# A change to a kernel

A Trainium2 kernel in Tile. Each change is traced through the code before it is run; then its result is given, and at the end why.

## The inputs

From the reference program:

~~~python
D_MODEL = 1024
BATCH = 1
SEQ = 256
DEPTH = 2
D_MIX = D_MODEL
HEAD_DIM = 64
RWKV_WIDTH = D_MIX // 2
RWKV_HEADS = RWKV_WIDTH // HEAD_DIM
MOBA_WIDTH = D_MIX - RWKV_WIDTH
MOBA_HEADS = MOBA_WIDTH // HEAD_DIM
DECAY_LORA = 64
ICLR_LORA = 64
GATE_LORA = 128
RWKV_PROJ = 3 * RWKV_WIDTH + DECAY_LORA + ICLR_LORA + GATE_LORA
MOBA_PROJ = 3 * MOBA_WIDTH
D_PROJ = RWKV_PROJ + MOBA_PROJ
LNX_EPS = 64e-5
MOBA_BLOCK = 256
MOBA_TOPK = 3
MOBA_Q_CHUNK = 16
REL_BUCKETS = 32
REL_MAX_DISTANCE = 1024
MEM_LEN = 256
XATTN_HEADS = 4
XATTN_HEAD_DIM = D_MODEL // XATTN_HEADS
D_FF = ((8 * D_MODEL // 3 + 127) // 128) * 128
FFN_RES_WEIGHT = 0.5
NORM_EPS = 1e-6
kernel_name = "hybrid_rwkv7_moba_macaron"
_drawn_inputs = setup_inputs
def setup_inputs(seed: int = 0) -> dict:
    key = jax.random.key(seed)
    ks = iter(jax.random.split(key, 40))
    f32 = jnp.float32
    def nrm(shape, scale):
        return scale * jax.random.normal(next(ks), shape, f32)
    def dense(fan_in, fan_out):
        return nrm((DEPTH, fan_in, fan_out), fan_in ** -0.5)
    def gain(n):
        return 1.0 + nrm((DEPTH, n), 0.02)
    W = RWKV_WIDTH
    return {
        "x": nrm((BATCH, SEQ, D_MODEL), 1.0),
        "mem": nrm((BATCH, MEM_LEN, D_MODEL), 1.0),
        "rel_bias": nrm((MOBA_HEADS, REL_BUCKETS), 0.5),
        "final_norm_g": 1.0 + nrm((D_MODEL,), 0.02),
        "ffn1_norm_g": gain(D_MODEL),
        "ffn1_w_in": dense(D_MODEL, 2 * D_FF),
        "ffn1_w_out": dense(D_FF, D_MODEL),
        "mix_norm_g": gain(D_MODEL),
        "w_mix_in": dense(D_MODEL, D_PROJ),
        "w_mix_out": dense(D_MIX, D_MODEL),
        "rwkv_mu": jax.random.uniform(next(ks), (DEPTH, RWKV_PROJ), f32),
        "rwkv_w0": jnp.linspace(-6.0, -1.0, W, dtype=f32)[None, :] + nrm((DEPTH, W), 0.1),
        "rwkv_w_up": nrm((DEPTH, DECAY_LORA, W), 0.5 * DECAY_LORA ** -0.5),
        "rwkv_a0": nrm((DEPTH, W), 0.1),
        "rwkv_a_up": dense(ICLR_LORA, W),
        "rwkv_g_up": dense(GATE_LORA, W),
        "rwkv_k_k": 0.85 + nrm((DEPTH, W), 0.02),
        "rwkv_k_a": 1.0 + nrm((DEPTH, W), 0.02),
        "rwkv_r_k": nrm((DEPTH, RWKV_HEADS, HEAD_DIM), 0.1),
        "rwkv_ln_g": gain(W),
        "rwkv_ln_b": nrm((DEPTH, W), 0.02),
        "xattn_norm_g": gain(D_MODEL),
        "mem_norm_g": gain(D_MODEL),
        "xattn_w_q": dense(D_MODEL, D_MODEL),
        "xattn_w_kv": dense(D_MODEL, 2 * D_MODEL),
        "xattn_w_o": dense(D_MODEL, D_MODEL),
        "ffn2_norm_g": gain(D_MODEL),
        "ffn2_w_in": dense(D_MODEL, 2 * D_FF),
        "ffn2_w_out": dense(D_FF, D_MODEL),
    }
def setup_inputs(seed=0):
    import zlib
    import numpy as np
    out = dict(_drawn_inputs(seed))
    spreads = {}
    factors = {'final_norm_g': 3.007,
     'ffn1_norm_g': 4.018,
     'rwkv_w_up': 2.992,
     'rwkv_a0': 2.693,
     'rwkv_k_k': 8.0,
     'rwkv_k_a': 4.998,
     'rwkv_ln_g': 5.605,
     'rwkv_ln_b': 5.243,
     'xattn_norm_g': 8.0,
     'mem_norm_g': 8.0,
     'ffn2_norm_g': 5.361}
    for name, (base, spread) in spreads.items():
        noise = np.random.default_rng([zlib.crc32(name.encode()), seed]).standard_normal(out[name].shape)
        drawn = base * np.exp(spread * noise) if base else spread * noise
        out[name] = jnp.asarray(drawn.astype(out[name].dtype))
    for name, factor in factors.items():
        out[name] = (out[name] * factor).astype(out[name].dtype)
    return out
~~~

## The kernel

This version passes the check below. Parts that the changes do not touch are left out, as marked.

~~~python
import math
from itertools import islice
from contextlib import ExitStack, nullcontext
import concourse.bass as bass
import concourse.tile as tile
from concourse import mybir
FT = mybir.dt.float32
FR = mybir.dt.float32r
I32 = mybir.dt.int32
AF = mybir.ActivationFunctionType
OP = mybir.AluOpType
AX = mybir.AxisListType
D = 1024
S = 256
L = 2
DFF = 2816
NB = DFF // 256
KT = D // 128
CH = 64
NCH = S // CH
NORM_EPS = 1e-6
LNX_EPS = 64e-5
DECAY_C = math.exp(-0.5)
NEG = -1e30
XA, XBB, XY = 1.3, 0.0, 1.2
XI, XM, XC, XG = 1.0, 2.6, 1.2, 1.0
SQ = 3
AF_, AO = (7, 5), (3, 3)
HN, HM = 2, ("square", "scaled")
CU = {"b": 1, "ffn": 1, "out": 1, "tail": 2, "a": 2, "q": 2, "qk": 1, "v": 1, "w": 1}
RS = -0.5 * (3.0 / 8.0) ** 3
WB = 5
HEAP = {"e": 14, "xn": 4, "kv": 2, "sv": 2, "mo": 6, "ym": 2}
SMALL = {"k1": 6, "k2": 4, "k3": 2, "k4": 6, "n16": 4, "n1": 6, "nr": 4}
BANKS = {"acc": 4, "tr": 2, "pm": 2}
G_FFN1, G_MIX, G_XA, G_MEM, G_FFN2 = 0, 8, 16, 24, 32
P_MU, P_W0, P_A0, P_KK, P_KA, P_RK, P_LNG, P_LNB = 40, 54, 58, 62, 66, 70, 74, 78
NPAR = 82
C_ID, C_MB, C_MK, C_BO, C_IND, C_SCAN, C_EYE, C_PAR = 0, 128, 256, 384, 512, 514, 770, 1026
NCON = 1028
def body(tc, ctx, I, out):
    nc = tc.nc
    cons = ctx.enter_context(tc.tile_pool(name="cons", bufs=1))
    wp = ctx.enter_context(tc.tile_pool(name="wp", bufs=1))
    hp = ctx.enter_context(tc.tile_pool(name="hp", bufs=1))
    sp = ctx.enter_context(tc.tile_pool(name="sp", bufs=1))
    ps = ctx.enter_context(tc.tile_pool(name="ps", bufs=1, space=bass.MemoryType.PSUM))
    dr = ctx.enter_context(tc.tile_pool(name="dr", bufs=1, space=bass.MemoryType.DRAM))
    V = nc.vector
    A = nc.scalar
    count = [0]
    loads = []
    marks, hold = {}, []
    def nm(p):
        count[0] += 1
        return f"{p}{count[0]}"
    def H(shape, dt=FT, name="h", tag="e"):
        return hp.tile(shape, dt, name=nm(name), tag=tag, bufs=HEAP[tag])
    def SM(shape, dt=FT, name="s", tag="sm"):
        return sp.tile(shape, dt, name=nm(name), tag=tag, bufs=SMALL.get(tag, 8))
    def BANK(tag):
        return ps.tile([128, 512], FT, name=nm(tag), tag=tag, bufs=BANKS[tag])
    def tt(out_, a, b, op):
        return V.tensor_tensor(out=out_, in0=a, in1=b, op=op)
    def stt(out_, a, s, b, op0, op1):
        V.scalar_tensor_tensor(out_, a, s, b, op0=op0, op1=op1)
    def copy(out_, in_, **k):
        return A.activation(out_, in_, AF.Copy, **k)
    def split(hi, lo, src):
        c = copy(hi, src)
        tt(lo, src, hi.bitcast(FT), OP.subtract)
        return c.ins
    def in_two(z):
        return z[:, 0:256], z[:, 256:512]
    def after(ins):
        return tc.issue_after(ins[0]) if ins else nullcontext()
    def mm(o, a, b, start=True, stop=True):
        nc.tensor.matmul(o, a, b, start=start, stop=stop, skip_group_check=True)
    def mm3(o, a, b, first, last):
        mm(o, a[0], b[0], first, False)
        mm(o, a[0], b[1], False, False)
        mm(o, a[1], b[0], False, last)
    def load(src, cuts, heap=False):
        raw = wp.tile([128, 2048], FT, name=nm("raw"), tag="raw", bufs=2)
        loads.append(nc.sync.dma_start(raw, src).ins)
        halves, pieces = [], []
        for i in range(2):
            if heap:
                hi, lo = (H([128, 1024], FR, "wb") for _ in range(2))
            else:
                hi, lo = (wp.tile([128, 1024], FR, name=nm(t), tag=t, bufs=WB) for t in ("whi", "wlo"))
# ... lines 92 to 97 left out
    def unit(src, cuts, heap=False, behind=()):
        halves, pieces = preload.pop() if preload else load(src, cuts, heap)
        with ExitStack() as st:
            if hold and hold.pop():
                for m in HM:
                    st.enter_context(tc.issue_after(marks[m]))
            for i, z in enumerate(pieces):
                with after(behind if 2 * i >= len(pieces) else []):
                    split(*z)
        return halves
# ... lines 108 to 111 left out
        def square():
            if n == 1:
                stt(t, r, v, r, OP.mult, OP.mult)
            else:
                tt(t, r, r, OP.mult)
                tt(t, t, v, OP.mult)
# ... lines 118 to 123 left out
    x = [cons.tile([128, D], FT, name=f"x{t}") for t in range(2)]
    con = cons.tile([128, NCON], FT, name="con")
    par = cons.tile([128, L, NPAR], FT, name="par")
    nc.scalar.dma_start(par[:, 0, 0:8], I["params"][:, 0, 0:8])
    ident = con[:, C_ID:C_ID + 128]
    omu = cons.tile([128, L, 14], FT, name="omu")
    aux = cons.tile([128, L, 12], FT, name="aux")
    def aux_params():
        with tc.issue_after(loads[-1]):
            nc.sync.dma_start(con[:, 128:NCON], I["consts"][:, 128:NCON])
            nc.sync.dma_start(par[:, 0, 8:NPAR], I["params"][:, 0, 8:NPAR])
            nc.sync.dma_start(par[:, 1, :], I["params"][:, 1, :])
        V.tensor_scalar(omu, par[:, :, P_MU:P_MU + 14], -1.0, 1.0, op0=OP.mult, op1=OP.add)
        V.tensor_scalar(aux[:, :, 0:4], par[:, :, P_KK:P_KK + 4], -RS, None, op0=OP.mult)
        V.tensor_scalar(aux[:, :, 4:8], par[:, :, P_KA:P_KA + 4], -1.0, None, op0=OP.mult)
        V.tensor_scalar(aux[:, :, 8:12], par[:, :, P_LNG:P_LNG + 4], RS, None, op0=OP.mult)
    def norm_rows(xt):
        ss = SM([128, 2], name="ss", tag="n2")
        for n in range(2):
            junk = SM([128, 512], name="junk", tag="k2")
            marks["square"] = A.activation(junk, xt[:, n * 512:(n + 1) * 512], AF.Square, scale=1.0 / 32.0,
                                           accum_out=ss[:, n:n + 1]).ins
        v = SM([128, 1], name="v", tag="n1")
        V.tensor_scalar(v, ss[:, 0:1], ss[:, 1:2], NORM_EPS, op0=OP.add, op1=OP.add)
        return rsqrt(v, 1, "n1")
    def spread(rs):
        p = BANK("tr")
        for t, r in enumerate(rs):
            rb = SM([128, 128], name="rb", tag="k1")
            V.tensor_scalar(rb, r.to_broadcast([128, 128]), RS, None, op0=OP.mult)
            nc.tensor.transpose(p[:, t * 128:(t + 1) * 128], rb, ident)
        rT = H([128, S], name="rT", tag="mo")
        copy(rT, p[:, 0:S])
        return rT
    def norm_T(xt, t, put):
        r = norm_rows(xt)
        for n in range(2):
            xs = SM([128, 512], name="xs", tag="k2")
            marks["scaled"] = V.tensor_scalar(xs, xt[:, n * 512:(n + 1) * 512], r, RS, op0=OP.mult,
                                              op1=OP.mult).ins
            p = BANK("tr").rearrange("p (k t) -> p k t", k=4)
            for k in range(4):
                nc.tensor.transpose(p[:, k, :], xs[:, k * 128:(k + 1) * 128], ident)
            put(n, p)
    def XT(tag="xn"):
        return [H([128, 2, 2, S], FR, "xt", tag) for _ in range(4)]
    def tok(xT, k, t):
        return tuple(xT[k // 2][:, k % 2, i, t * 128:(t + 1) * 128] for i in range(2))
    def feat(xT, k):
        return tuple(xT[k // 2][:, k % 2, i, :] for i in range(2))
    def put_pair(xT, j, src):
        split(xT[j][:, :, 0, :], xT[j][:, :, 1, :], src)
    def normed(g):
# ... lines 177 to 181 left out
            def put(n, p):
                for k in range(4):
                    kk = 4 * n + k
                    hi, lo = tok(xT, kk, t)
                    with after(last[-1:]):
                        c = copy(hi, p[:, k, :], scale=g[:, kk:kk + 1]).ins
                    stt(lo, p[:, k, :], g[:, kk:kk + 1], hi.bitcast(FT), OP.mult, OP.subtract)
                    if pieces:
                        with after([c]):
                            last.append(split(*pieces[kk]))
# ... lines 192 to 194 left out
    def proj_b(xT, ws):
        ws = [tuple(a.rearrange("p (k n) -> p k n", k=2) for a in h) for h in ws]
        acc = []
        for t in range(2):
            acc.append(BANK("acc"))
            for k in range(KT):
                mm3(acc[t], tok(xT, k, t), tuple(a[:, k % 2, :] for a in ws[k // 2]),
                    k == 0, k == KT - 1)
            yield acc[t]
    ready = []
    def ahead(src, u):
        if u == 0:
            ready.clear()
        ready.extend(unit(src[u], CU["b"], True))
    def col_a(acc, xT, w):
        w = tuple(a.rearrange("p (k m) -> p k m", k=KT) for a in w)
        for k in range(KT):
            mm3(acc, tuple(a[:, k, :] for a in w), feat(xT, k), k == 0, k == KT - 1)
    def proj_a(xT, src, cuts):
        acc = BANK("acc").rearrange("p (c t) -> p c t", c=2)
        for c, w in enumerate(unit(src, cuts)):
            col_a(acc[:, c, :], xT, w)
        return acc
    def proj_out(lhs, src, nk, scale, post, following=None, split_tail=False):
        acc = [[BANK("acc") for _ in range(2)] for _ in range(2)]
        nu = nk // 2
        def do(w, k, t, n):
            mm3(acc[t][n], lhs(k, t), tuple(a[:, n * 512:(n + 1) * 512] for a in w),
                k == 0, k == nk - 1)
# ... lines 224 to 252 left out
    def run(gen):
        for _ in gen:
            pass
    def ffn(xT, w_in, w_out, post, following, early=None, first=None, scale=None):
        early = early or {}
        hT = [None] * (DFF // 256)
        def put_h(j, i, p):
            if hT[j] is None:
                hT[j] = H([128, 2, 2, S], FR, "hT")
            split(hT[j][:, i, 0, :], hT[j][:, i, 1, :], p)
# ... lines 263 to 271 left out
        for j in range(2, DFF // 128):
            sums = []
            for half_ in unit(w_in[j], CU["ffn"]):
                w = tuple(a.rearrange("p (k m) -> p k m", k=KT) for a in half_)
                acc = BANK("acc")
                for k in range(KT):
                    mm(acc, w[0][:, k, :], xT[k // 2][:, k % 2].rearrange("p i t -> p (i t)"),
                       k == 0, False)
                    mm(acc[:, 0:S], w[1][:, k, :], feat(xT, k)[0], False, k == KT - 1)
                z = SM([128, S], name="z", tag="k1")
                copy(z, acc[:, S:2 * S])
                tt(z, acc[:, 0:S], z, OP.add)
                if scale and not sums:
                    tt(z, z, scale[1], OP.mult)
                sums.append(z)
            A.activation(sums[0], sums[0], AF.Silu)
            tt(sums[0], sums[0], sums[1], OP.mult)
            put_h(j // 2, j % 2, sums[0])
            for f in early.get(j, ()):
                f()
        run(proj_out(lambda k, t: tok(hT, k, t), w_out, DFF // 128, scale[2] if scale else [0.5] * 2,
                     post, following))
    mems = []
    def mem_tokens():
        for t in range(2):
            mems.append(H([128, D], name="mem"))
            with tc.issue_after(loads[-1]):
                nc.sync.dma_start(mems[t], I["mem"][t])
        for n in range(2):
            mems.append(H([128, 4, S], name="memT"))
            with tc.issue_after(loads[-1]):
                nc.sync.dma_start(mems[2 + n], I["memt"][:, 4 * n:4 * n + 4, :])
    def mem_norm():
        rT = spread([norm_rows(mems[t]) for t in range(2)])
        for n in range(2):
            m = mems[2 + n]
            nc.gpsimd.tensor_tensor(out=m, in0=m, in1=rT[:, None, :].to_broadcast([128, 4, S]), op=OP.mult)
            for l in range(L):
                o = H([128, 4, S], name="memG")
                for k in range(4):
                    c = G_MEM + 4 * n + k
                    nc.gpsimd.tensor_scalar(o[:, k, :], m[:, k, :], par[:, l, c:c + 1], None, op0=OP.mult)
                nc.gpsimd.dma_start(scr_mem[l, n], o.rearrange("p c t -> p (c t)"))
    def mem_load(l):
        m = [H([128, 4, S], name="memT", tag="sv") for _ in range(2)]
        for n in range(2):
            nc.gpsimd.dma_start(m[n].rearrange("p c t -> p (c t)"), scr_mem[l, n])
        return m
    def mem_operand(m):
        mT = XT()
        for j in range(4):
            src = m[j // 2][:, 2 * (j % 2):2 * (j % 2) + 2, :]
            copy(mT[j][:, :, 0, :], src)
            marks["memory" if j else "first"] = tt(mT[j][:, :, 1, :], src, mT[j][:, :, 0, :].bitcast(FT), OP.subtract).ins
        return mT
    def xattn(l, xT, kTf, vx, post, following):
        v, vgen = vx
        kT = XT("e")
        for j in range(4):
            put_pair(kT, j, kTf[j // 2][:, 2 * (j % 2):2 * (j % 2) + 2, :])
        qT = XT("e")
        oT = [None] * 4
        P_ = {}
        def scores(h):
            put_pair(qT, h, proj_a(xT, I["w_q"][l, h], CU["q"]))
            s = BANK("pm").rearrange("p (t m) -> p t m", t=2)
            for t in range(2):
                for k in range(2):
                    mm3(s[:, t, :], tok(qT, 2 * h + k, t), feat(kT, 2 * h + k), k == 0, k == 1)
            m = SM([128, 2], name="m", tag="n2")
            V.tensor_reduce(m, s, axis=AX.X, op=OP.max)
            V.tensor_scalar(m, m, -1.0 / 16.0, None, op0=OP.mult)
            e = SM([128, 2, S], name="e", tag="k2")
            z = SM([128, 2], name="z", tag="n2")
            for t in range(2):
                A.activation(e[:, t, :], s[:, t, :], AF.Exp, bias=m[:, t:t + 1], scale=1.0 / 16.0,
                             accum_out=z[:, t:t + 1])
            V.reciprocal(z, z)
# ... lines 350 to 352 left out
        def mixv(h):
            e = P_[h]
            p = BANK("tr").rearrange("p (k t) -> p k t", k=2)
            for t in range(2):
                for k in range(2):
                    nc.tensor.transpose(p[:, k, t * 128:(t + 1) * 128],
                                        e[:, t, k * 128:(k + 1) * 128], ident)
            pT = tuple(SM([128, 2, S], FR, name="pT", tag="k2") for _ in range(2))
            split(pT[0], pT[1], p)
            o = BANK("pm").rearrange("p (c t) -> p c t", c=2)
            for c in range(2):
                for k in range(2):
                    c0 = (h % 2) * 256 + c * 128
                    mm3(o[:, c, :], tuple(v[h // 2][k][:, i, c0:c0 + 128] for i in range(2)),
                        tuple(a[:, k, :] for a in pT), k == 0, k == 1)
            oT[h] = H([128, 2, 2, S], FR, "oT", "xn")
            put_pair(oT, h, o)
        vgen()
        for h in range(4):
            scores(h)
            if h:
                mixv(h - 1)
        og = proj_out(lambda k, t: tok(oT, k, t), I["w_o"][l], KT, None, post, following)
        next(og)
        mixv(3)
        run(og)
    scr_t = dr.tile([8, 384], FT, name="scr_t")
    scr_b = dr.tile([128, 8 * 384], FT, name="scr_b")
    table = []
    def bias_load():
        oh = SM([32, S], name="oh", tag="k2")
        rel = SM([32, 8], name="rel", tag="n16")
        table.extend((rel, oh))
        with tc.issue_after(loads[-1]):
            nc.sync.dma_start(oh, I["onehot"])
            nc.sync.dma_start(rel, I["rel_t"])
    def moba_bias():
        rel, oh = table
        u = SM([8, 384], name="u", tag="k2")
        V.memset(u[:, 256:384], NEG)
        p = BANK("pm")
        mm(p[0:8, 0:S], rel, oh)
        copy(u[:, 0:S], p[0:8, 0:S], scale=8.0)
        nc.gpsimd.dma_start(scr_t, u)
        t = scr_t[:, :]
        nc.gpsimd.dma_start(scr_b, bass.AP(tensor=t.tensor, offset=t.offset, ap=[[0, 128], [1, 8 * 384]]))
    def moba(qT, kT, v, yT):
        scr = scr_b[:, :]
        cols = (slice(0, 128), slice(128, 384))
        probs, pTs = {}, {}
        def load_bias(p):
            if p < 4:
                bias[p] = SM([128, 2, S], name="bp", tag="k3")
                nc.gpsimd.dma_start(bias[p], bass.AP(
                    tensor=scr.tensor, offset=scr.offset + 2 * p * 384 + 127,
                    ap=[[8 * 384 - 1, 128], [384, 2], [1, S]]))
# ... lines 409 to 433 left out
        def turned(p):
            lg = probs.pop(p)
            q = [BANK("acc")[:, 0:384].rearrange("p (k t) -> p k t", k=3) for _ in range(2)]
            for e in range(2):
                for k in range(3):
                    nc.tensor.transpose(q[e][:, k, :], lg[e][:, k * 128:(k + 1) * 128], ident)
            pT = [SM([128, 3, 128], name="mpT", tag="k4") for _ in range(2)]
            for e in range(2):
                copy(pT[1 - e], q[1 - e])
            pTs[p] = pT
        def values(p):
            pT = pTs.pop(p)
            o = BANK("acc")
            for t in range(2):
                for k in range(t + 1):
                    for e in range(2):
                        h = 2 * p + e
                        mm(o[half(e), t * 128:(t + 1) * 128], v[k][:, h * 64:h * 64 + 64],
                           pT[e][:, t + k, :], k == 0, k == t)
            split(yT[0][:, p, :], yT[1][:, p, :], o[:, 0:S])
# ... lines 454 to 463 left out
    scr_mem = dr.tile([L, 2, 128, D], FT, name="scr_mem")
    UA = cons.tile([128, 16, 32], FT, name="UA")
    nc.gpsimd.memset(UA, 0.0)
    def half(e):
        return slice(e * 64, e * 64 + 64)
    def rwkv(l, xT, yT):
        P = lambda c, p: par[:, l, c + p:c + p + 1]
        X = lambda c, p: aux[:, l, c + p:c + p + 1]
        f2 = lambda z: z.rearrange("p c t -> p (c t)")
        ch = lambda z: z.rearrange("p c (n t) -> p c n t", n=NCH)
        ups = H([128, 1024], name="ups")
        nc.gpsimd.dma_start(ups, I["ups"][l])
        def shifted(u, dst):
            acc = proj_a(xT, I["w_mixa"][l, u], CU["a"])
            for c in range(2):
                ct = 2 * u + c
                copy(dst[:, c, :], acc[:, c, :], scale=omu[:, l, ct:ct + 1])
                stt(dst[:, c, 1:S], acc[:, c, 0:S - 1], P(P_MU, ct), dst[:, c, 1:S], OP.mult, OP.add)
        wa = SM([128, 2, S], name="wa", tag="k2")
        shifted(0, wa)
        A.activation(wa[0:64, 0, :], wa[0:64, 0, :], AF.Tanh)
        A.activation(wa[:, 1, :], wa[:, 1, :], AF.Sigmoid)
        k, r, v = (H([128, 4, S], name="rkv") for _ in range(3))
        shifted(1, k[:, 0:2])
        sg, a, g, G1 = (H([128, 4, S], name=n) for n in ("sg", "a", "g", "G1"))
        low = [[BANK(tag).rearrange("p (c t) -> p c t", c=2) for _ in range(2)] for tag in ("pm", "tr")]
        for p in range(4):
            for which in range(2):
                rr = half(which)
                mm(low[p // 2][which][:, p % 2, :], ups[rr, p * 128:(p + 1) * 128], wa[rr, 0, :])
        for p in range(4):
            for which in range(2):
                A.activation((sg, a)[which][:, p, :], low[p // 2][which][:, p % 2, :], AF.Sigmoid,
                             bias=P((P_W0, P_A0)[which], p))
        for j in range(2):
            ac = BANK("acc").rearrange("p (c t) -> p c t", c=2)
            for c in range(2):
                p = 2 * j + c
                mm(ac[:, c, :], ups[:, 512 + p * 128:512 + (p + 1) * 128], wa[:, 1, :])
            for c in range(2):
                V.tensor_scalar(G1[:, 2 * j + c, :], ac[:, c, :], X(8, 2 * j + c), None, op0=OP.mult)
            copy(g[:, 2 * j:2 * j + 2, :], ac)
        shifted(2, k[:, 2:4])
        kk = H([128, 4, S], name="kk")
        sq = H([128, 4, S], name="sq")
        for p in range(4):
            V.tensor_scalar(kk[:, p, :], k[:, p, :], X(0, p), None, op0=OP.mult)
        A.activation(sq, kk, AF.Square, scale=1.0 / RS)
        Lc = H([128, 4, S], name="Lc")
        for p in range(4):
            V.tensor_tensor_scan(Lc[:, p, :], con[:, C_SCAN:C_SCAN + S], sg[:, p, :], 0.0,
                                 op0=OP.mult, op1=OP.add)
        G = H([128, 4, NCH, 65], name="G")
        nc.gpsimd.memset(G[:, :, :, 0:1], 1.0)
        A.activation(G[:, :, :, 1:65], ch(Lc), AF.Exp, scale=-DECAY_C)
        Gi = H([128, 4, S], name="Gi")
        A.activation(Gi, Lc, AF.Exp, scale=DECAY_C)
        shifted(3, r[:, 0:2])
        pn = BANK("pm")
        for t in range(2):
            for p in range(4):
                mm(pn[:, t * 8 + 2 * p:t * 8 + 2 * p + 2], sq[:, p, t * 128:(t + 1) * 128],
                   con[:, C_IND:C_IND + 2])
        nv = SM([128, 16], name="nv", tag="n16")
        V.tensor_scalar(nv, pn[:, 0:16], 1e-24, None, op0=OP.max)
        rn = rsqrt(nv, 16, "n16")
        rb = H([128, 16, 64], name="rb")
        V.tensor_copy(rb, rn[:, :, None].to_broadcast([128, 16, 64]))
        km = H([128, 4, S], name="km")
        for p in range(4):
            A.activation(km[:, p, :], a[:, p, :], AF.Identity, bias=X(4, p), scale=P(P_KA, p))
        stt(f2(km), f2(km), 1.0, f2(k), OP.add, OP.mult)
        shifted(4, r[:, 2:4])
        for j in range(2):
            nb = BANK("tr").rearrange("p (c t) -> p c t", c=2)
            for c in range(2):
                for t in range(2):
                    s0 = t * 8 + 2 * (2 * j + c)
                    nc.tensor.transpose(nb[:, c, t * 128:(t + 1) * 128], rb[:, s0:s0 + 2, :], ident)
            tt(kk[:, 2 * j:2 * j + 2, :], nb, kk[:, 2 * j:2 * j + 2, :], OP.mult)
        stt(f2(a), f2(a), -1.0, f2(kk), OP.mult, OP.mult)
        shifted(5, v[:, 0:2])
        shifted(6, v[:, 2:4])
        pv = lambda z, cp: ch(z)[:, :, 2 * cp:2 * cp + 2, :].rearrange("p c n t -> p n c t")
        uc = lambda e: slice(e * 64, e * 64 + 64)
        dc = lambda e: slice((1 - e) * 64, (1 - e) * 64 + 64)
        BK = [H([128, 2, 4, 128], name="BK") for _ in range(2)]
        for cp in range(2):
            tt(BK[cp][:, :, :, 0:64], pv(a, cp), pv(Gi, cp), OP.mult)
            tt(BK[cp][:, :, :, 64:128], pv(km, cp), pv(Gi, cp), OP.mult)
        BV = km
        for p in range(4):
            stt(BV[:, p, :], r[:, p, :], P(P_RK, p), km[:, p, :], OP.mult, OP.mult)
        ZL = [[None, None] for _ in range(2)]
        for cp in range(2):
            Gp = lambda i: G[:, :, 2 * cp:2 * cp + 2, i:i + 64]
            two = lambda z: ch(z)[:, :, 2 * cp:2 * cp + 2, :]
            tt(two(kk), two(kk), Gp(0), OP.mult)
            tt(two(r), two(r), Gp(1), OP.mult)
            for e in range(2):
                hs = half(e)
                ZL[e][cp] = H([128, 2, 4, 128], name="ZL")
                copy(ZL[e][cp][hs, :, :, uc(e)], pv(kk, cp)[hs])
                copy(ZL[e][cp][hs, :, :, dc(e)], pv(r, cp)[hs])
        yield XA
        yield XBB
        XB = [H([128, 2, 4, 128], name="XB") for _ in range(2)]
        BT = [H([128, 2, 4, 128], name="BT") for _ in range(2)]
        quads = [slice(32 * b, 32 * b + 32) for b in range(4)]
        UD = SM([128, 16, 4, 4, 2], name="UD", tag="k2")
        for c in range(NCH):
            cp, cc = divmod(c, 2)
            pxs = [BANK(("pm", "tr")[cc]).rearrange("p (c t) -> p c t", c=4) for _ in range(2)]
            for p in range(4):
                for e in range(2):
                    hs = half(e)
                    for i in range(2):
                        mm(pxs[i][half(e ^ i), p, :], BK[cp][hs, cc, p, half(i)], ZL[e][cp][hs, cc, p, :])
            tt(XB[cp][:, cc], pxs[0], con[:, None, C_MB:C_MB + 128].to_broadcast([128, 4, 128]), OP.mult)
            for e in range(2):
                ho = half(1 - e)
                tt(ZL[e][cp][ho, cc], pxs[1][ho], con[ho, None, C_MK:C_MK + 128].to_broadcast([64, 4, 128]),
                   OP.mult)
            yield 2 * XY
            if cc:
                for b in range(4):
                    c0 = (b // 2) * 64 + (b % 2) * 32
                    z = XB[cp][quads[b], :, :, c0:c0 + 32]
                    copy(UD[quads[b], :, 2 * cp:2 * cp + 2].rearrange("p i n c b -> p (n c) b i"),
                         z.rearrange("p n c (b i) -> p (n c) b i", b=2))
                    r16 = slice(32 * b, 32 * b + 16)
                    nc.gpsimd.tensor_copy(UA[r16, cp * 8:cp * 8 + 8, 16:32],
                                          z[0:16, :, :, 16:32].rearrange("p n c t -> p (n c) t"))
        yield None
        UT = SM([128, 16, 2, 16], name="UT", tag="k2")
        V.transpose(UT.rearrange("p i b j -> p (i b j)"), UD.rearrange("p i n c b -> p (i n c b)"))
        both = SM([128, 512], name="both", tag="k2")
        ub, mb = (z.rearrange("p (a b) -> p a b", a=16) for z in in_two(both))
        ud, md = (z.rearrange("p (x r) -> p x r", x=2)[:, :, c:c + 128].rearrange(
# ... lines 603 to 605 left out
        V.tensor_scalar(ubT, UT[:, :, 0, :], par2[0], None, op0=OP.mult)
        stt(ubT, UT[:, :, 1, :], par2[1], ubT, OP.mult, OP.add)
        nc.gpsimd.tensor_copy(mb, con[:, C_EYE:C_EYE + 256].rearrange("p (a b) -> p a b", a=16))
        for c in range(NCH):
            cp, cc = divmod(c, 2)
            pb = BANK(("tr", "pm")[cc]).rearrange("p (c t) -> p c t", c=4)
            for p in range(4):
                nc.tensor.transpose(pb[:, p, :], BK[cp][:, cc, p, :], ident)
            copy(BT[cp][:, cc, :, 0:64], pb[:, :, 0:64])
            for e in range(2):
                copy(BT[cp][half(1 - e), cc, :, 64:128], pb[half(e), :, 64:128])
        for i in range(6, -1, -1):
            n = 7 - i
# ... lines 619 to 626 left out
            yield 2 * XI
        lo, hi = slice(0, 8), slice(8, 16)
        pr = SM([128, 8, 8, 8], name="pr", tag="k2")
        um2 = SM([128, 8, 8], name="um2", tag="k1")
        tt(pr, mb[:, hi, None, hi].to_broadcast([128, 8, 8, 8]),
           ub[:, None, lo, hi].to_broadcast([128, 8, 8, 8]), OP.mult)
        V.tensor_reduce(um2, pr, axis=AX.X, op=OP.add)
        yield 2 * XI
        pr = SM([128, 8, 8, 8], name="pr", tag="k2")
        tt(pr, um2[:, :, None, :].to_broadcast([128, 8, 8, 8]),
           mb[:, lo, lo].rearrange("p l c -> p c l")[:, None, :, :].to_broadcast([128, 8, 8, 8]), OP.mult)
        V.tensor_reduce(mb[:, hi, lo], pr, axis=AX.X, op=OP.add)
        M, W2 = (SM([128, 16, 32], name=n, tag="k2") for n in ("M", "W2"))
        for z, zz in ((mb.rearrange("p a b -> p b a"), M), (mb, W2)):
            ex = SM([128, 16, 2, 16], name="ex", tag="k2")
            for b in range(2):
                V.tensor_scalar(ex[:, :, b, :], z, par2[b], None, op0=OP.mult)
            marks["inverse"] = V.transpose(zz.rearrange("p n (b i) -> p i n b", b=2), ex.rearrange("p i b j -> p (i b j)")).ins
        W = H([128, 16, 64], name="W")
        for e in range(2):
            nc.gpsimd.memset(W[e * 64 + 32:e * 64 + 64, :, 0:32], 0.0)
        SV = []
        pvt = []
        def values(c):
            if c >= NCH:
                return
            sv = H([128, 4, 2, 2, 64], name="SV", tag="sv")
            t, f = divmod(c, 2)
            if f == 0:
                pvt[:] = [BANK("tr").rearrange("p (c t) -> p c t", c=4)]
                for p in range(4):
                    nc.tensor.transpose(pvt[0][:, p, :], v[:, p, t * 128:(t + 1) * 128], ident)
            for e in range(2):
                copy(sv[half(1 - e), :, e, :, :],
                     pvt[0][half(f), :, None, e * 64:e * 64 + 64].to_broadcast([64, 4, 2, 64]))
            SV.append(sv)
        values(0)
        for e in range(2):
            nc.gpsimd.memset(SV[0][half(e), :, e, 0, :], 0.0)
        hq = [slice(e * 64, e * 64 + 32) for e in range(2)]
        hr = [slice(e * 64 + 32, e * 64 + 64) for e in range(2)]
        def inverse(cp):
            ix = slice(cp * 8, cp * 8 + 8)
            at = lambda i: cp * 8 + i
            T1, TB = (SM([128, 8, 32], name=n, tag="k1") for n in ("T1", "TB"))
            p1 = BANK("tr")[:, 0:256].rearrange("p (c t) -> p c t", c=8)
            for i in range(8):
                for q in quads:
                    mm(p1[q, i, :], UA[q, at(i), :], M[q, at(i), :])
            copy(T1, p1)
            yield XM
            p2, p3 = (z.rearrange("p (c t) -> p c t", c=8) for z in in_two(BANK("tr")))
            for i in range(8):
                for q in hq:
                    mm(p3[q, i, :], W2[q, at(i), :], T1[q, i, :])
            for i in range(8):
                for q in quads:
                    mm(p2[q, i, :], T1[q, i, :], W2[q, at(i), :])
            for q in hq:
                tt(M[q, ix, :], p3[q], M[q, ix, :], OP.add)
            tt(W2[:, ix, :], p2, W2[:, ix, :], OP.add)
            yield XM
            p4 = BANK("tr")[:, 0:256].rearrange("p (c t) -> p c t", c=8)
            for i in range(8):
                for e in range(2):
                    mm(p4[hr[e], i, :], XB[cp][hq[e], i // 4, i % 4, e * 64 + 32:e * 64 + 64],
                       M[hq[e], at(i), :])
            for e in range(2):
                copy(TB[hr[e]], p4[hr[e]])
                copy(W[hq[e], ix, 0:32], W2[hq[e], ix, :])
                copy(W[hr[e], ix, 32:64], W2[hr[e], ix, :])
            yield XM
            p5 = BANK("tr")[:, 0:256].rearrange("p (c t) -> p c t", c=8)
            for i in range(8):
                for e in range(2):
                    mm(p5[hq[e], i, :], TB[hr[e], i, :], W2[hr[e], at(i), :])
            for e in range(2):
                copy(W[hq[e], ix, 32:64], p5[hq[e]])
            yield XM
        levels = inverse(0)
        yield next(levels)
        values(1)
        yield from levels
        second = inverse(1)
        for j in range(2):
            pb = BANK("pm").rearrange("p (c t) -> p c t", c=2)
            for c in range(2):
                mm(pb[:, c, :], con[:, C_BO:C_BO + 128], BV[:, 2 * j + c, :])
            tt(BV[:, 2 * j:2 * j + 2, :], pb, v[:, 2 * j:2 * j + 2, :], OP.mult)
        for p in range(4):
            stt(BV[:, p, :], BV[:, p, :], P(P_LNB, p), g[:, p, :], OP.add, OP.mult)
        ys = []
        def chunk(c):
            cp, cc = divmod(c, 2)
            pz = BANK("pm").rearrange("p (c e t) -> p c e t", c=4, e=2)
            sv = SV[c]
            def from_state(part):
                for p in range(4):
                    for e in range(2):
                        o = half(e ^ part)
                        mm(pz[o, p, part, :], ZL[e][cp][:, cc, p, o], sv[:, p, e, 0, :], part == 0 and p == 0,
                           False)
            from_state(0)
            R = SM([128, 4, 64], name="R", tag="k1")
            V.tensor_copy(R, pz[:, :, 0, :])
            if c:
                values(c + 1)
            yield XC
            pa = BANK("pm").rearrange("p (s c t) -> p s c t", s=2, c=4)
            for p in range(4):
                for e in range(2):
                    mm(pa[half(e), 0, p, :], W[half(e), c * 4 + p, :], R[half(e), p, :])
            copy(sv[half(0), :, 0, 1, :], pa[half(0), 0])
            V.tensor_copy(sv[half(1), :, 1, 1, :], pa[half(1), 0])
            yield XC
            from_state(1)
            if c < NCH - 1:
                for p in range(4):
                    for e in range(2):
                        mm(pa[half(e), 1, p, :], BT[cp][:, cc, p, half(e)], sv[:, p, e, 1, :])
                ge = G[:, :, c, 64:65].to_broadcast([128, 4, 64])
                st = SM([128, 4, 64], name="st", tag="k1") if c else None
                for e in range(2):
                    hs = half(e)
                    src = pa[hs, 1]
                    if c:
                        tt(st[hs], src, sv[hs, :, e, 0, :], OP.add)
                        src = st[hs]
                    tt(SV[c + 1][hs, :, e, 0, :], src, ge[hs], OP.mult)
                yield XC
            for p in range(4):
                for e in range(2):
                    mm(pz[half(1 - e), p, 1, :], XB[cp][half(e), cc, p, dc(e)], sv[half(e), p, e, 1, :],
                       False, True)
            if cc == 0:
                ys[:] = [SM([128, 2, 4, 64], name="y", tag="k2")]
            y = ys[0]
            copy(y[:, cc], pz[:, :, 1, :])
            if cc == 0:
                return
            y = y.rearrange("p n c t -> p (n c) t")
            mu = SM([128, 8], name="mu", tag="n8")
            V.tensor_reduce(mu, y, axis=AX.X, op=OP.add, negate=True)
            V.tensor_scalar(mu, mu, 1.0 / 64.0, None, op0=OP.mult)
            tt(y, y, mu[:, :, None].to_broadcast([128, 8, 64]), OP.add)
            y2 = SM([128, 8, 64], name="y2", tag="k2")
            A.activation(y2, y, AF.Square, scale=0.125)
            va = SM([128, 8], name="va", tag="n8")
            V.tensor_reduce(va, y2, axis=AX.X, op=OP.add)
            V.tensor_scalar(va, va, LNX_EPS, None, op0=OP.add)
            rv = rsqrt(va, 8, "n8")
            yield XG
            tt(y, y, rv[:, :, None].to_broadcast([128, 8, 64]), OP.mult)
            yf = SM([128, 4, 128], name="yf", tag="k2")
            for i in range(2):
                py = BANK("tr").rearrange("p (c t) -> p c t", c=4)
                for p in range(4):
                    nc.tensor.transpose(py[0:64, p, :], y[:, i * 4 + p, :], ident)
                for e in range(2):
                    hs = half(e)
                    tt(yf[hs, :, i * 64:i * 64 + 64], py[0:64, :, half(1 - e)],
                       G1[hs, :, (2 * cp + i) * 64:(2 * cp + i) * 64 + 64], OP.mult)
            tt(yf, yf, BV[:, :, cp * 128:cp * 128 + 128], OP.add)
            split(yT[cp][0], yT[cp][1], yf)
        for c in range(NCH):
            for w in chunk(c):
                if c < 2:
                    next(second, None)
                    w *= 2
                yield w
    def mix(l, xT, post):
        mv = [H([128, 512], name="mv", tag="mo") for _ in range(2)]
        for t, acc in enumerate(proj_b(xT, ready)):
            copy(mv[t], acc)
        ym = (H([128, 4, S], FR, "yh", "ym"), H([128, 4, S], FR, "yl", "ym"))
        yr = [[H([128, 4, 128], FR, "yr", "mo") for _ in range(2)] for _ in range(2)]
        kT = []
        v = []
        def v_block(mT, n):
            v.append([H([128, 2, 512], FR, "v") for _ in range(2)])
            acc = [BANK(("acc", "pm")[n]) for _ in range(2)]
            for u in range(2):
                for i, w in enumerate(unit(I["w_v"][l, 2 * n + u], CU["vw"[n]],
                                          behind=() if n or u else [marks["first"]])):
                    w = tuple(a.rearrange("p (k n) -> p k n", k=2) for a in w)
                    for t in range(2):
                        for j in range(2):
                            k = 4 * u + 2 * i + j
                            mm3(acc[t], tok(mT, k, t), tuple(a[:, j, :] for a in w), k == 0, k == KT - 1)
                    yield 2.6
            for t in range(2):
                split(v[n][t][:, 0, :], v[n][t][:, 1, :], acc[t])
        def lhs(k, t):
            if k < 4:
                return tuple(a[:, k, t * 128:(t + 1) * 128] for a in ym)
            return tuple(a[:, k - 4, :] for a in yr[t])
        og = proj_out(lhs, I["w_mixo"][l], KT, None, post, split_tail=True)
        def pieces(xT, src, dst):
            acc = BANK("acc").rearrange("p (c t) -> p c t", c=2)
            for c, w in enumerate(unit(src, CU["qk"])):
                col_a(acc[:, c, :], xT, w)
                if c:
                    copy(dst, acc)
                yield 2.6
        q, k = ([H([128, 2, S], name="mqk", tag="mo") for _ in range(2)] for _ in range(2))
        memT = mem_load(l)
        att = moba(q, k, mv, ym)
        next(att)
        def early():
            for j in range(2):
                for i, z in enumerate((q, k)):
                    yield from pieces(xT, I["w_mixa"][l, 7 + 2 * i + j], z[j])
        def late(mT):
            kT.extend(H([128, 4, S], name="kT", tag="kv") for _ in range(2))
            for u in range(4):
                yield from pieces(mT, I["w_k"][l, u], kT[u // 2][:, 2 * (u % 2):2 * (u % 2) + 2, :])
        def others(mT):
            yield from v_block(mT, 0)
            ks = late(mT)
            yield from islice(ks, 5)
            for i, w in enumerate(att):
                yield w
                if i % 4 == 1:
                    yield from islice(ks, 1)
            yield from ks
            for _ in islice(og, 2):
                yield 5.2
        fill = early()
        due = 0.0
        for w in rwkv(l, xT, yr):
            if w is None:
                run(fill)
                mT = mem_operand(memT)
                fill = others(mT)
                due = 0.0
            else:
                due += w
                while due > 0:
                    due -= next(fill, 1e9)
        run(fill)
        run(og)
        return kT, (v, lambda: run(v_block(mT, 1)))
    norms = [(l, g) for l in range(L) for g in (G_FFN1, G_MIX, G_XA, G_FFN2)]
    ops = [normed(par[:, l, g:g + 8]) for l, g in norms]
    def last(t):
        r = norm_rows(x[t])
        o = H([128, D], name="o")
        for n in range(2):
            s = slice(n * 512, (n + 1) * 512)
            tt(o[:, s], x[t][:, s], gf[:, s], OP.mult)
        for n in range(2):
            s = slice(n * 512, (n + 1) * 512)
            if n:
                copy(o[:, s], o[:, s], scale=r)
            else:
                V.tensor_scalar(o[:, s], o[:, s], r, None, op0=OP.mult)
# ... lines 883 to 885 left out
    def start():
        warm, lut = (SM([128, 128], name=n, tag="k3") for n in ("warm", "lut"))
        V.memset(warm, 0.0)
        nc.gpsimd.memset(lut[:, 0:1], 0.0)
        A.activation(lut[:, 0:1], lut[:, 0:1], AF.Silu)
        pw = BANK("pm")
        for _ in range(8):
            mm(pw[:, 0:128], warm, warm)
        g = par[:, 0, G_FFN1:G_FFN1 + 8]
        xr = [H([128, 4, S], name="xr", tag="ym") for _ in range(2)]
        raw = [wp.tile([128, 2048], FT, name=nm("raw"), tag="raw", bufs=2) for _ in range(2)]
        for a, b in ((0, 1), (1, 2), (2, 4), (4, 6), (6, 8)):
            i = a // 4
            nc.sync.dma_start(xr[i][:, a - 4 * i:b - 4 * i, :], I["xt"][:, a:b, :])
            c = slice((a - 4 * i) * 512, (b - 4 * i) * 512)
            nc.sync.dma_start(raw[i][:, c], I["w_f1i"][0, i][:, c])
        nc.sync.dma_start(x[0], I["x"][0])
        nc.scalar.dma_start(con[:, C_ID:C_ID + 128], I["consts"][:, C_ID:C_ID + 128])
        acc = [BANK("acc") for _ in range(2)]
        for k in range(KT):
            if k % 2 == 0:
                w = [wp.tile([128, 2, 512], FR, name=nm(t), tag=t, bufs=WB) for t in ("whi", "wlo")]
# ... lines 908 to 926 left out
    first, scale = start()
# ... lines 928 to 934 left out
        kT, vx = mix(l, xT[1], post[1])
# ... lines 936 to 958 left out
def _onehot(np):
    n = np.arange(255, -1, -1)
    nf = np.maximum(n, 1).astype(np.float32)
    large = 16 + (np.log(nf / np.float32(16)) / np.float32(math.log(64.0)) * np.float32(16)).astype(np.int32)
    b = np.where(n < 16, n, np.minimum(large, 31))
    return (np.arange(32)[:, None] == b[None, :]).astype(np.float32)
def _layout(np, z):
    z = {k: np.asarray(v) for k, v in z.items()}
    def k_rows(w, kt, n):
        l, k, _ = w.shape
        return np.ascontiguousarray(
            w.reshape(l, k // (128 * kt), kt, 128, n).transpose(0, 1, 3, 2, 4)).reshape(l, -1, 128, kt * n)
    def col_pairs(w):
        l, _, n = w.shape
        return np.ascontiguousarray(
            w.reshape(l, KT, 128, n // 256, 2, 128).transpose(0, 3, 2, 4, 1, 5)).reshape(l, n // 256, 128, 2048)
    def blocks(w):
        l, _, n = w.shape
        w = w.reshape(l, 2, 4, 128, n // 512, 512).transpose(0, 4, 1, 3, 2, 5)
        return np.ascontiguousarray(w).reshape(l, n // 256, 128, 2048)
    def gate_up(w):
        g, u = w[:, :, :DFF], w[:, :, DFF:]
        first = blocks(np.concatenate([g[:, :, :256], u[:, :, :256]], 2))
        rest = np.stack([g[:, :, 256:].reshape(L, D, -1, 128), u[:, :, 256:].reshape(L, D, -1, 128)], 3)
        return np.concatenate([first, col_pairs(rest.reshape(L, D, -1))], 1)
    wi = z["w_mix_in"]
    W = 512
# ... lines 986 to 991 left out
    def cols(a):
        return a.reshape(L, -1, 128).transpose(0, 2, 1)
    mu = z["rwkv_mu"]
    mu = np.concatenate([mu[:, 3 * W:], mu[:, W:2 * W], mu[:, 0:W], mu[:, 2 * W:3 * W]], 1)
# ... lines 996 to 1023 left out
def kernel(**inputs):
# ... lines 1025 to 1029 left out
    I = {k[3:-5]: nc.dram_tensor(k, a.shape, mybir.dt.from_np(a.dtype), kind="ExternalInput").ap()
         for k, a in arrays.items()}
    out = nc.dram_tensor("out_0_dram", (1, S, D), FT, kind="ExternalOutput").ap()
# ... lines 1033 to 1038 left out
~~~

## The check

Each version is built for the chip and then run in the instruction-level simulator with its race detector on. The run must end, and the outputs must be finite and agree with the reference within bounds. A version can fail by a data race, a semaphore race, a deadlock, NaN or inf, wrong values, a read of memory that it has not written, or a refusal by the build. The simulator fills memory that was never written with NaN and refuses most reads of bytes that still belong to an earlier tile. Tile gives a tile its slot at its first write; tiles of one tag take their slots in the order in which the code first writes them, while other ready work may be reordered; a deadlock over slots is found when the kernel is built.

## Change 1, to the kernel above

~~~diff
--- before.py
+++ after.py
@@ -30,8 +30,8 @@
 CU = {"b": 1, "ffn": 1, "out": 1, "tail": 2, "a": 2, "q": 2, "qk": 1, "v": 1, "w": 1}
 RS = -0.5 * (3.0 / 8.0) ** 3
 WB = 5
-HEAP = {"e": 14, "xn": 4, "kv": 2, "sv": 2, "mo": 6, "ym": 2}
-SMALL = {"k1": 6, "k2": 4, "k3": 2, "k4": 6, "n16": 4, "n1": 6, "nr": 4}
+HEAP = {"e": 15, "xn": 4, "kv": 2, "sv": 2, "mo": 6, "ym": 2}
+SMALL = {"k1": 6, "k2": 4, "k3": 2, "k4": 4, "n16": 4, "n8": 4, "n1": 6, "nr": 4}
 BANKS = {"acc": 4, "tr": 2, "pm": 2}
 G_FFN1, G_MIX, G_XA, G_MEM, G_FFN2 = 0, 8, 16, 24, 32
 P_MU, P_W0, P_A0, P_KK, P_KA, P_RK, P_LNG, P_LNB = 40, 54, 58, 62, 66, 70, 74, 78
@@ -328,7 +328,8 @@
         v, vgen = vx
         kT = XT("e")
         for j in range(4):
-            put_pair(kT, j, kTf[j // 2][:, 2 * (j % 2):2 * (j % 2) + 2, :])
+            with after([marks["chunk", 1]]):
+                put_pair(kT, j, kTf[j // 2][:, 2 * (j % 2):2 * (j % 2) + 2, :])
         qT = XT("e")
         oT = [None] * 4
         P_ = {}
@@ -513,9 +514,8 @@
         for p in range(4):
             V.tensor_tensor_scan(Lc[:, p, :], con[:, C_SCAN:C_SCAN + S], sg[:, p, :], 0.0,
                                  op0=OP.mult, op1=OP.add)
-        G = H([128, 4, NCH, 65], name="G")
-        nc.gpsimd.memset(G[:, :, :, 0:1], 1.0)
-        A.activation(G[:, :, :, 1:65], ch(Lc), AF.Exp, scale=-DECAY_C)
+        G = H([128, 4, S], name="G")
+        A.activation(G, Lc, AF.Exp, scale=-DECAY_C)
         Gi = H([128, 4, S], name="Gi")
         A.activation(Gi, Lc, AF.Exp, scale=DECAY_C)
         shifted(3, r[:, 0:2])
@@ -556,10 +556,9 @@
             stt(BV[:, p, :], r[:, p, :], P(P_RK, p), km[:, p, :], OP.mult, OP.mult)
         ZL = [[None, None] for _ in range(2)]
         for cp in range(2):
-            Gp = lambda i: G[:, :, 2 * cp:2 * cp + 2, i:i + 64]
             two = lambda z: ch(z)[:, :, 2 * cp:2 * cp + 2, :]
-            tt(two(kk), two(kk), Gp(0), OP.mult)
-            tt(two(r), two(r), Gp(1), OP.mult)
+            tt(two(kk)[:, :, :, 1:64], two(kk)[:, :, :, 1:64], two(G)[:, :, :, 0:63], OP.mult)
+            tt(two(r), two(r), two(G), OP.mult)
             for e in range(2):
                 hs = half(e)
                 ZL[e][cp] = H([128, 2, 4, 128], name="ZL")
@@ -679,13 +678,16 @@
             for i in range(8):
                 for q in hq:
                     mm(p3[q, i, :], W2[q, at(i), :], T1[q, i, :])
+            for q in hq:
+                tt(M[q, ix, :], p3[q], M[q, ix, :], OP.add)
+            yield XM / 2
             for i in range(8):
                 for q in quads:
                     mm(p2[q, i, :], T1[q, i, :], W2[q, at(i), :])
-            for q in hq:
-                tt(M[q, ix, :], p3[q], M[q, ix, :], OP.add)
-            tt(W2[:, ix, :], p2, W2[:, ix, :], OP.add)
-            yield XM
+            for z, c in ((hr, slice(32, 64)), (hq, slice(0, 32))):
+                for q in z:
+                    tt(W[q, ix, c], p2[q], W2[q, ix, :], OP.add)
+            yield XM / 2
             p4 = BANK("tr")[:, 0:256].rearrange("p (c t) -> p c t", c=8)
             for i in range(8):
                 for e in range(2):
@@ -693,21 +695,17 @@
                        M[hq[e], at(i), :])
             for e in range(2):
                 copy(TB[hr[e]], p4[hr[e]])
-                copy(W[hq[e], ix, 0:32], W2[hq[e], ix, :])
-                copy(W[hr[e], ix, 32:64], W2[hr[e], ix, :])
             yield XM
             p5 = BANK("tr")[:, 0:256].rearrange("p (c t) -> p c t", c=8)
             for i in range(8):
                 for e in range(2):
-                    mm(p5[hq[e], i, :], TB[hr[e], i, :], W2[hr[e], at(i), :])
+                    mm(p5[hq[e], i, :], TB[hr[e], i, :], W[hr[e], at(i), 32:64])
             for e in range(2):
                 copy(W[hq[e], ix, 32:64], p5[hq[e]])
             yield XM
         levels = inverse(0)
         yield next(levels)
         values(1)
-        yield from levels
-        second = inverse(1)
         for j in range(2):
             pb = BANK("pm").rearrange("p (c t) -> p c t", c=2)
             for c in range(2):
@@ -715,6 +713,8 @@
             tt(BV[:, 2 * j:2 * j + 2, :], pb, v[:, 2 * j:2 * j + 2, :], OP.mult)
         for p in range(4):
             stt(BV[:, p, :], BV[:, p, :], P(P_LNB, p), g[:, p, :], OP.add, OP.mult)
+        yield from levels
+        second = inverse(1)
         ys = []
         def chunk(c):
             cp, cc = divmod(c, 2)
@@ -728,7 +728,7 @@
                            False)
             from_state(0)
             R = SM([128, 4, 64], name="R", tag="k1")
-            V.tensor_copy(R, pz[:, :, 0, :])
+            marks["chunk", c] = V.tensor_copy(R, pz[:, :, 0, :]).ins
             if c:
                 values(c + 1)
             yield XC
@@ -744,7 +744,7 @@
                 for p in range(4):
                     for e in range(2):
                         mm(pa[half(e), 1, p, :], BT[cp][:, cc, p, half(e)], sv[:, p, e, 1, :])
-                ge = G[:, :, c, 64:65].to_broadcast([128, 4, 64])
+                ge = ch(G)[:, :, c, 63:64].to_broadcast([128, 4, 64])
                 st = SM([128, 4, 64], name="st", tag="k1") if c else None
                 for e in range(2):
                     hs = half(e)
@@ -767,8 +767,7 @@
             y = y.rearrange("p n c t -> p (n c) t")
             mu = SM([128, 8], name="mu", tag="n8")
             V.tensor_reduce(mu, y, axis=AX.X, op=OP.add, negate=True)
-            V.tensor_scalar(mu, mu, 1.0 / 64.0, None, op0=OP.mult)
-            tt(y, y, mu[:, :, None].to_broadcast([128, 8, 64]), OP.add)
+            stt(y, mu[:, :, None].to_broadcast([128, 8, 64]), 1.0 / 64.0, y, OP.mult, OP.add)
             y2 = SM([128, 8, 64], name="y2", tag="k2")
             A.activation(y2, y, AF.Square, scale=0.125)
             va = SM([128, 8], name="va", tag="n8")
@@ -778,14 +777,13 @@
             yield XG
             tt(y, y, rv[:, :, None].to_broadcast([128, 8, 64]), OP.mult)
             yf = SM([128, 4, 128], name="yf", tag="k2")
+            py = BANK("tr").rearrange("p (c t) -> p c t", c=4)
             for i in range(2):
-                py = BANK("tr").rearrange("p (c t) -> p c t", c=4)
                 for p in range(4):
-                    nc.tensor.transpose(py[0:64, p, :], y[:, i * 4 + p, :], ident)
-                for e in range(2):
-                    hs = half(e)
-                    tt(yf[hs, :, i * 64:i * 64 + 64], py[0:64, :, half(1 - e)],
-                       G1[hs, :, (2 * cp + i) * 64:(2 * cp + i) * 64 + 64], OP.mult)
+                    for e in range(2):
+                        ho = half(1 - e)
+                        mm(py[half(e), p, i * 64:i * 64 + 64], y[ho, i * 4 + p, :], ident[ho, ho])
+            tt(yf, py, G1[:, :, cp * 128:cp * 128 + 128], OP.mult)
             tt(yf, yf, BV[:, :, cp * 128:cp * 128 + 128], OP.add)
             split(yT[cp][0], yT[cp][1], yf)
         for c in range(NCH):
@@ -843,10 +841,10 @@
         def others(mT):
             yield from v_block(mT, 0)
             ks = late(mT)
-            yield from islice(ks, 5)
+            yield from islice(ks, 4)
             for i, w in enumerate(att):
                 yield w
-                if i % 4 == 1:
+                if i in (2, 5, 8, 10):
                     yield from islice(ks, 1)
             yield from ks
             for _ in islice(og, 2):
~~~

### Trace

1. Hunks in order.
- `HEAP["e"]` 14→15, `k4` 6→4, `n8` from the default 8→4.
- `xattn`: the `put_pair` calls into `kT` run under `after([marks["chunk", 1]])`.
- `G`: [128,4,4,65]→[128,4,256], and the GpSimd memset of ones goes.
- `kk`/`r` scaling uses shifted slices of `G`.
- `inverse`: the p3 add comes before the p2 matmuls, there is an extra yield, sums go into `W` directly, and p5 reads `W`.
- The `BV` block moves ahead of `yield from levels`.
- `marks["chunk", c]` is added; `ge` uses index 63.
- The mean subtraction becomes one `stt`.
- `py`: two banks of transposes become one bank of 64×64 matmuls.
- `others`: `ks` pacing changes.

2. Space. The largest `e` tile was `G`, 4·4·65·4 = 4160 B; now it is 4096 B among the printed ones (`W`, `BK`, `rb`, `hT`). 14·4160 = 58240 becomes 15·4096 = 61440, so +3200. `mpT` is 3·128·4 = 1536 B, so `k4` gives −3072 at that size. `n8` tiles padded to 32 B give −128. The net is 0 B, so space does not grow if 1536 B is the largest `k4` tile; the other users of that tag, if any, are in the omitted part of `moba`.

3. Do four `k4` slots block? `turned(p)` writes two `mpT` tiles and `values(p)` pops and reads them. Two pairs fit. Whether the probabilities share the tag is in omitted lines of `moba`. From what is printed, no tile waits on a reader that itself waits on that tile. This stays a residual risk.

4. Do four `n8` slots suffice? Per even/odd pair: `mu`, `va`, then what `rsqrt` allocates (partly omitted; its visible names are `r`, `t`). `mu` is last read by the `stt` before `va` is written. Even with two more tiles the live set is at most 3, plus the dead `mu`. The next `mu`, at chunk 3, comes after `rv` was used in chunk 1. Closed for the visible names.

5. `G` values. Old index 0 was 1.0 and index i was exp of step i−1. Old `Gp(0)` multiplied step 0 by 1 and step t by the exponential at t−1. The new line leaves `kk` step 0 alone and multiplies steps 1..63 by `G` 0..62, an equal result with 63 elements on each operand. `Gp(1)` covered indices 1..64, which is now `two(G)` 0..63. Old `64:65` is step 63, and `ch(G)[:, :, c, 63:64]` is [128,4,1], which broadcasts to [128,4,64]. `A.activation(G, Lc, ...)` writes every element, so no byte depends on the removed memset.

6. `inverse`, order of values. p3 = W2ᵀT1 and p2 = T1ᵀW2 used the old `W2` in both versions. The M add changes only `M`, which the p2 matmuls do not read. `W2` is now never updated; who reads it afterwards? p4 reads `XB` and `M`; p5 formerly read `W2[hr]` updated and now reads `W[hr, at(i), 32:64]`, which received p2+W2 in the same `hr` rows. `W[hq, ix, 0:32]` receives the other sum. `W[hr, :, 0:32]` is the memset zero and `W[hq, ix, 32:64]` comes from p5. All four blocks of `W` are written before `pa` reads them.

7. Bank sharing there. p2 and p3 are halves of one `tr` bank. The Vector engine reads p3 while the Tensor engine could start p2: is that a collision? The PSUM page of the Trainium skill puts the collision at bank × quadrant for any two engines, so an order is required. Both are views of one tile and the framework serializes same-bank pairs of two engines within a tensor, so p2 waits. `start=True` clears bits, not data, and nothing accumulates in this bank. Each new `tt` has one PSUM input and one SBUF input starting in the same quadrant: legal.

8. Generator counts. `inverse` has five yields now. `next(second, None)` runs once per yield of chunks 0 and 1: chunk 0 yields 3 times (XC, XC, XC), chunk 1 yields 4 (with XG), making 7. The fifth call executes the p5 copies. Chunk 2, the first to read `W` at index 8 and above, is emitted later. Every block is thus written in time.

9. `tr` slots (2) with the bank held across the added yield. Call 1 follows chunk 0 segment 1 (p1); call 2 writes p3 and holds bank A; call 3 writes p2 and ends A. `values(2)` takes its `pvt` bank in chunk 1 segment 1, after call 3. Then p4 (call 4) and p5 (call 5) rotate through the other slot. `pvt` of t=1 lives until `values(3)` in chunk 2, while chunk 1's `py` needs one slot, now one bank instead of two. For `inverse(0)`, `values(1)` finishes the first `pvt` right after segment 1. At most two are live.

10. `k2` (4) and `k1`. `M` is last read at call 4 and `W2` at call 3. Chunk 0's `y` comes after call 3 and is a second live tile, beside `M`; chunk 1's `y2` and `yf` come after call 6, when `M` and `W2` are free. `T1` is live over calls 1..3, beside `R`, and `TB` only from call 4; six slots hold them.

11. Moved `BV` block. It reads `BV`, `v`, `g` and `C_BO`, all written earlier, and uses `pm` banks released by the `tt` that follows each. Its reader, the `yf` add, comes later. `values(1)` only reads `pvt`. No reader moved ahead of a writer.

12. `stt(y, mu..., 1/64, y, mult, add)` gives mu/64 + y with mu the negated sum: the same mean subtraction, with identical input and output positions for `y`.

13. `py`. Head e sits in `y` rows half(1−e), since `from_state(1)` and the later matmul write `pz[half(1 - e), p, 1, :]`. The stationary operand `y[ho, i*4+p, :]` is 64 tokens × 64 values and the moving `ident[ho, ho]` is a 64×64 identity on the same partitions, so the output is values × tokens at half(e), columns i·64. The old code placed the same numbers in `yf[hs, :, i*64...]`. p=0..3, i=0,1, e=0,1 cover 128 partitions × 512 columns, exactly one 2 KiB bank, so `tt(yf, py, G1...)` reads only written bytes, with one PSUM input.

14. Row-tile hazard in `py`. e=0 uses rows 64–127 and writes partitions 0–63; e=1 uses rows 0–63 and writes 64–127. The PSUM page quotes a vendor caution against different row tiles in one bank at once, while its measured error is for one bank × quadrant. These outputs never share a quadrant, and any one half is always written from one row tile. The measured collision condition is not met; the vendor's wider wording leaves a little doubt. Each `start=True` clears bits in its own quadrants only, with no open sum there.

15. `marks["chunk", 1]` is set in `rwkv`, which `mix` exhausts before returning `kT`, so the key exists at `xattn`. The edge goes from later Vector instructions to an earlier one. The Scalar copy may take an `e` slot early, but chunk 1 allocates no `e` tile, so no cycle closes.

16. `ks` has 8 steps: 4 up front and up to 4 at i = 2, 5, 8, 10; `yield from ks` takes any remainder. A half-done piece holds one `acc` bank over att steps 3–5 and 9–10. Formerly it was held over steps 0–1 and 6–9. `turned` needs two and `values` one of the three left. What the omitted lines of `moba` need is not visible.

17. Weighing. No wrong operand, unwritten byte or cycle appears. The riskiest new access is p5's read of `W[hr, at(i), 32:64]`, closed by `tt(W[q, ix, c], p2[q], W2[q, ix, :], OP.add)` over `hr`. Doubt remains over `k4` at four slots. The forecast is a pass.

Verdict before the run: it passes the check (chance of passing: 83 in 100).

### Result

The version passed the check. It also gave the right result on a Trainium2 chip.

## Why change 1 passed

A near version deadlocked:

~~~text
DeadlockException: Deadlock detected!
Tile W532_3212 (needed by I-3213, InstMemset from kernel.py::647) is waiting for a slot of tag 'e' of pool 'hp' (bufs=14); all of that tag's slots are held by BT458_2680, BT459_2681, G1394_2190, G410_2302, XB456_2678, XB457_2679, ZL446_2629, ZL447_2632, ZL448_2637, ZL449_2640, km423_2397, rkv384_2119, v498_3042, v499_3043.
Tile bp1624_10013 (needed by I-10014, InstDMACopy from kernel.py::406) is waiting for a slot of tag 'k3' of pool 'sp' (bufs=2); all of that tag's slots are held by bp1438_8599, bp1614_9966.
[cut]
~~~

From that version to this one (the hunks that bear on the fault; 5 others are left out):

~~~diff
--- before.py
+++ after.py
@@ -31,6 +31,6 @@
 RS = -0.5 * (3.0 / 8.0) ** 3
 WB = 5
-HEAP = {"e": 14, "xn": 4, "kv": 2, "sv": 2, "mo": 6, "ym": 2}
-SMALL = {"k1": 6, "k2": 4, "k3": 2, "k4": 6, "n16": 4, "n1": 6, "nr": 4}
+HEAP = {"e": 15, "xn": 4, "kv": 2, "sv": 2, "mo": 6, "ym": 2}
+SMALL = {"k1": 6, "k2": 4, "k3": 2, "k4": 4, "n16": 4, "n8": 4, "n1": 6, "nr": 4}
 BANKS = {"acc": 4, "tr": 2, "pm": 2}
 G_FFN1, G_MIX, G_XA, G_MEM, G_FFN2 = 0, 8, 16, 24, 32
@@ -514,7 +515,6 @@
             V.tensor_tensor_scan(Lc[:, p, :], con[:, C_SCAN:C_SCAN + S], sg[:, p, :], 0.0,
                                  op0=OP.mult, op1=OP.add)
-        G = H([128, 4, NCH, 65], name="G")
-        nc.gpsimd.memset(G[:, :, :, 0:1], 1.0)
-        A.activation(G[:, :, :, 1:65], ch(Lc), AF.Exp, scale=-DECAY_C)
+        G = H([128, 4, S], name="G")
+        A.activation(G, Lc, AF.Exp, scale=-DECAY_C)
         Gi = H([128, 4, S], name="Gi")
         A.activation(Gi, Lc, AF.Exp, scale=DECAY_C)
~~~

The tightest place is the slot for `W`. The near run stopped at its memset with all 14 `e` slots held: 2 `BT`, `G1`, `G`, 2 `XB`, 4 `ZL`, `km`, one `rkv` (by its number, `v`), and 2 `v` tiles of `v_block`, kept for `xattn`. The `bp` wait on `k3` is likely a consequence.

The rule comes from the section on the check and the message: a tile needs a free slot at its first write. `"e": 15` supplies the fifteenth.

The kernel before change 1 passed with 14 and, as far as the printed lines show, the same code up to `W`. What likely protected it (no run shows this): `inverse` updated `W2` and p5 read `W2`, so only the final copies needed `W`. The `tr` banks could rotate on to `values(2)`, whose transposes are the last reads of `v`, and that freed a slot. The near version's `inverse` is not printed; it probably already has `tt(W[q, ix, c], p2[q], W2[q, ix, :], OP.add)` and a p5 that reads `W`. If so, the p2 bank waits for `W`, p5 cannot be written first, and the later `pvt` queues behind it, so `v` stays held.

`G` at [128, 4, S], `k4` at 4 and `n8` at 4 pay for the slot; for the `e` tag alone the smaller `G` gives 15·4096 = 61440 against 15·4160 = 62400. The transpose, `marks` and edge edits are not named by the message; their separate effect is not run.

The trace in hindsight. The forecast pass stood, but the deciding place was only half reached: step 2 took 15 slots purely as bytes, and no step counted the live `e` tiles at `W`, 14 plus `W` itself. Step 6 saw that the sums go into `W` and that p5 reads it, and step 9 counted `tr` banks, without joining either to `W`'s slot. Recounts hold: +3200 − 3072 − 128 = 0; five `inverse` yields against 3 + 4 calls; eight `ks` steps. Step 3 and part of steps 4 and 16 rested on omitted lines. The pass settles for the checker the doubts over `k4`, `n8` and `acc`. The row-tile doubt of step 14 is eased by the correct result on the chip.

To carry over. When a change makes a long-lived tile the direct destination of sums that once stayed in scratch, count the slots of its tag at its first write, and check whether freeing one of them depends on banks that now wait for that tile.
